# A change to a kernel

A Trainium2 kernel in Tile for eight cores. Each change is traced through the code before it is run; then its result is given, and at the end why.

## The inputs

From the reference program:

~~~python
D_MODEL = 2048
BATCH = 1
SEQ = 512
DEPTH = 2
SB_HEADS = 8
SB_HEAD_DIM = 128
SB_WIDTH = SB_HEADS * SB_HEAD_DIM
POOL_WINDOWS = (2, 4, 8, 16)
POOL_GROUPS = len(POOL_WINDOWS)
POOL_WIDTH = D_MODEL - SB_WIDTH
POOL_GROUP_DIM = POOL_WIDTH // POOL_GROUPS
MIX_WIDTH = SB_WIDTH + POOL_WIDTH
EVEN_IN = 4 * SB_WIDTH + 2 * POOL_WIDTH
BLOCK_Q = 128
RWKV_HEAD_DIM = 64
RWKV_HEADS = D_MODEL // RWKV_HEAD_DIM
DECAY_LORA = 96
ICLR_LORA = 96
GN_EPS = 64e-5
L2_EPS = 1e-12
LN_EPS = 1e-5
DEEPNORM_ALPHA = (2 * DEPTH) ** 0.25
DEEPNORM_BETA = (8 * DEPTH) ** -0.25
N_EVEN = (DEPTH + 1) // 2
N_ODD = DEPTH // 2
kernel_name = "hybrid_stickbreak_pool_rwkv7"
_drawn_inputs = setup_float32
def setup_float32(seed: int = 0) -> dict:
    key = jax.random.key(0)
    ks = list(jax.random.split(key, 32))
    f32 = jnp.float32
    def nrm(i, shape, scale):
        return scale * jax.random.normal(ks[i], shape, f32)
    def unif(i, shape, lo, hi):
        return jax.random.uniform(ks[i], shape, f32, lo, hi)
    D = D_MODEL
    H, N = RWKV_HEADS, RWKV_HEAD_DIM
    return {
        'x': nrm(0, (BATCH, SEQ, D), 1.0),
        'ev_w_in': nrm(1, (N_EVEN, D, EVEN_IN), D ** -0.5),
        'ev_w_pool': nrm(2, (N_EVEN, POOL_GROUPS, POOL_GROUP_DIM, POOL_GROUP_DIM), POOL_GROUP_DIM ** -0.5),
        'ev_pool_scale': 1.0 + nrm(3, (N_EVEN, POOL_WIDTH), 0.1),
        'ev_w_out': nrm(4, (N_EVEN, MIX_WIDTH, D), DEEPNORM_BETA * MIX_WIDTH ** -0.5),
        'od_mu': unif(5, (N_ODD, 6, D), 0.0, 1.0),
        'od_w_r': nrm(6, (N_ODD, D, D), D ** -0.5),
        'od_w_k': nrm(7, (N_ODD, D, D), D ** -0.5),
        'od_w_v': nrm(8, (N_ODD, D, D), D ** -0.5),
        'od_w_g': nrm(9, (N_ODD, D, D), D ** -0.5),
        'od_w0': unif(10, (N_ODD, D), -6.0, 1.0),
        'od_w1': nrm(11, (N_ODD, D, DECAY_LORA), D ** -0.5),
        'od_w2': nrm(12, (N_ODD, DECAY_LORA, D), 0.5 * DECAY_LORA ** -0.5),
        'od_a0': nrm(13, (N_ODD, D), 0.1),
        'od_a1': nrm(14, (N_ODD, D, ICLR_LORA), D ** -0.5),
        'od_a2': nrm(15, (N_ODD, ICLR_LORA, D), 0.5 * ICLR_LORA ** -0.5),
        'od_k_k': 0.85 + nrm(16, (N_ODD, D), 0.05),
        'od_k_a': 1.0 + nrm(17, (N_ODD, D), 0.05),
        'od_r_k': nrm(18, (N_ODD, H, N), 0.1),
        'od_gn_w': 1.0 + nrm(19, (N_ODD, D), 0.05),
        'od_gn_b': nrm(20, (N_ODD, D), 0.02),
        'od_w_o': nrm(21, (N_ODD, D, D), DEEPNORM_BETA * D ** -0.5),
        'ln_g': 1.0 + nrm(22, (DEPTH, D), 0.02),
        'ln_b': nrm(23, (DEPTH, D), 0.02),
    }
def setup_float32(seed=0):
    import zlib
    import numpy as np
    out = dict(_drawn_inputs(seed))
    spreads = {}
    factors = {'ev_pool_scale': 4.506,
     'od_w1': 8.0,
     'od_w2': 8.0,
     'od_a0': 8.0,
     'od_k_k': 38.881,
     'od_k_a': 6.398,
     'od_gn_w': 7.106,
     'od_gn_b': 26.939}
    for name, (base, spread) in spreads.items():
        noise = np.random.default_rng([zlib.crc32(name.encode()), seed]).standard_normal(out[name].shape)
        drawn = base * np.exp(spread * noise) if base else spread * noise
        out[name] = __import__('jax').numpy.asarray(drawn.astype(out[name].dtype))
    for name, factor in factors.items():
        out[name] = (out[name] * factor).astype(out[name].dtype)
    return out
def setup_inputs():
    return {k: jnp.asarray(v).astype(jnp.bfloat16) for k, v in setup_float32(0).items()}
~~~

## The kernel

This version passes the check below. Parts that the changes do not touch are left out, as marked.

~~~python
import math
from collections import deque
from contextlib import ExitStack
from concourse import mybir
import concourse.bass as bass
BF = mybir.dt.bfloat16
F32 = mybir.dt.float32
I32 = mybir.dt.int32
I16 = mybir.dt.int16
ACT = mybir.ActivationFunctionType
ALU = mybir.AluOpType
RG = [list(range(8))]
# ... lines 13 to 16 left out
ds = bass.ds
# ... lines 18 to 37 left out
def bc(ap, n):
    p, f = ap.shape
    return ap.unsqueeze(1).to_broadcast([p, n, f])
def kernel(tc, ins, outs):
    nc = tc.nc
    pid = nc.partition_id()
    V, S, G, T = nc.vector, nc.scalar, nc.gpsimd, nc.tensor
    with ExitStack() as es:
        cst = es.enter_context(tc.sbuf_pool(name="cst", bufs=1))
        ps = es.enter_context(tc.psum_pool(name="ps", bufs=1))
        def pt(dtype=F32, tag="ps", bufs=5):
            return ps.tile([128, 512] if dtype == F32 else [128, 1024], dtype, tag=tag, bufs=bufs, name="pst")
        def pj():
            return pt(F32, "pj", 3)
        def ag(o, i, stream):
            with tc.collective(replica_groups=RG, shared_outs=[o], sems=1, stream=stream) as cc:
                (r,) = cc.sems
                n = cc.remote_dma_broadcast_einops(o, i, remote_sem=r, repeat="R p f -> S p R f")
                cc.wait_inc(r, n, acquire=[o])
# ... lines 57 to 61 left out
        l0 = tc.sbuf_pool(name="l0", bufs=1)
        p0 = l0.__enter__()
        cnt = p0.tile([128, 16], F32, name="cnt")
        G.iota(cnt[:], pattern=[[1, 16]], base=1, channel_multiplier=0, allow_small_or_imprecise_dtypes=True)
        x = ins["x"][0]
        xr = cst.tile([128, 4, 2048], BF, tag="b0", name="xr")
        xview = x.rearrange("(a p) d -> p a d", p=128)
        win = ins["ev_w_in"][0].rearrange("(k p) n -> p k n", p=128)
        w4 = cst.tile([128, 4, 16, 128], BF, tag="b1", name="w4")
        wq, wk, wv, wga = [w4[:, i] for i in range(4)]
        wu = p0.tile([128, 16, 256], BF, name="wu")
        wgb = p0.tile([128, 16, 128], BF, name="wgb")
        grp = pid // 2
# ... lines 75 to 77 left out
        ldx(1)
        nc.sync.dma_start(out=wq, in_=win[:, :, ds(pid * 128, 128)])
        ldx(2)
# ... lines 81 to 88 stand in the diff
        rows = {}
        nrow = [0]
        def prm(name, src, n):
# ... lines 92 to 94 left out
        prm("mu", ins["od_mu"][0].rearrange("m (a f) -> (m a) f", a=2), 12)
        for nm in ["od_w0", "od_a0", "od_k_k", "od_k_a", "od_gn_w", "od_gn_b"]:
            prm(nm, ins[nm][:, :].rearrange("o (a f) -> (o a) f", a=2), 2)
        prm("od_r_k", ins["od_r_k"][0].flatten().rearrange("(a f) -> a f", a=2), 2)
        prm("g0", ins["ln_g"][0:1].rearrange("o (a f) -> (o a) f", a=2), 2)
        prm("b0", ins["ln_b"][0:1].rearrange("o (a f) -> (o a) f", a=2), 2)
        prm("ps", ins["ev_pool_scale"][0:1, :], 1)
        wpool = p0.tile([128, 2, 128], BF, name="wpool")
        nc.sync.dma_start(out=wpool[:], in_=ins["ev_w_pool"][0][0].rearrange("(i p) d -> p i d", p=128))
        gb = cst.tile([128, 2, 2, 256], BF, name="gb")
        for i, nm in enumerate(["ln_g", "ln_b"]):
            nc.sync.dma_start(out=gb[:, i, :, :], in_=ins[nm][:, :].unsqueeze(0).to_broadcast([128, 2, 256]))
        ident = cst.tile([128, 128], BF, name="ident")
# ... lines 108 to 112 left out
        G.affine_select(out=ident[:], in_=onesb[:], pattern=[[-1, 128]], compare_op=ALU.is_equal, fill=0.0, base=0, channel_multiplier=1)
        G.affine_select(out=ntri[:], in_=nones[:], pattern=[[-1, 128]], compare_op=ALU.is_ge, fill=0.0, base=0, channel_multiplier=1)
        xo = cst.tile([128, 4, 256], BF, name="xo")
        nc.sync.dma_start(out=xo[:], in_=xview[:, :, ds(pid * 256, 256)])
        wout = cst.tile([128, 16, 256], BF, tag="wo", name="wout")
        nc.sync.dma_start(out=wout[:], in_=ins["ev_w_out"][0].rearrange("(k p) n -> p k n", p=128))
        w1 = cst.tile([128, 2, 2, 96], BF, name="w1")
        nc.sync.dma_start(out=w1[:, 0, :, :], in_=ins["od_w1"][0].rearrange("(a p) n -> p a n", p=128))
        nc.sync.dma_start(out=w1[:, 1, :, :], in_=ins["od_a1"][0].rearrange("(a p) n -> p a n", p=128))
        w2 = cst.tile([96, 2, 256], BF, name="w2")
# ... lines 123 to 131 stand in the diff
            V.memset(tab[:, 2 * g:2 * g + 2, 3:4], float(2 ** (g + 1)))
        for k in range(1, 4):
            V.memset(tab[:, 2 * k:8, k - 1:k], 1.0)
        gsel = p0.tile([128, 4], F32, name="gsel")
        V.tensor_copy(gsel[:], tab[:, ds(pid, 1), :].rearrange("p a b -> p (a b)"))
# ... lines 137 to 139 left out
        xT = cst.tile([128, 16, 512], BF, tag="b2", name="xT")
        def trx(kt):
            pq = pt(BF)
            for a in range(4):
                T.transpose(pq[:, 128 * a:128 * a + 128], xr[:, a, 128 * kt:128 * kt + 128], ident[:])
            if kt % 2 == 0:
                V.tensor_copy(xT[:, kt, :], pq[:, 0:512])
            else:
                S.copy(xT[:, kt, :], pq[:, 0:512])
        oq = pj()
        ok = pj()
        def qk(o, w, r):
            for kt in r:
                T.matmul(o[:], w[:, kt, :], xT[:, kt, :], start=(kt == 0), stop=(kt == 15))
        for kt in range(8):
            trx(kt)
        qk(oq, wq, range(0, 8))
        for kt in range(8, 12):
            trx(kt)
        qk(oq, wq, range(8, 12))
        qk(ok, wk, range(0, 12))
        for kt in range(12, 16):
            trx(kt)
        qk(oq, wq, range(12, 16))
        qT = p0.tile([128, 512], BF, name="qT")
        S.activation(qT[:], oq[:], ACT.Copy, scale=128.0 ** -0.5)
        qk(ok, wk, range(12, 16))
        kT = p0.tile([128, 512], BF, name="kT")
        V.tensor_copy(kT[:], ok[:])
        def proj(w, c0=0):
            o = pj()
            for kt in range(16):
# ... lines 172 to 182 stand in the diff
            n = 512 - 128 * j
            z = pt()
            zp.append(z)
# ... lines 186 to 188 left out
            G.affine_select(out=d, in_=d, pattern=[[1, 128]], compare_op=ALU.is_gt, fill=0.0, base=0, channel_multiplier=-1)
        pooled = p0.tile([128, 2, 512], BF, name="pooled")
        def pool_group(i):
            uo = proj(wu, 128 * i)
            u = p0.tile([128, 512], F32, name="u")
            acc = p0.tile([128, 512], F32, name="accA")
            acc2 = p0.tile([128, 512], F32, name="accB")
            V.tensor_copy(u[:], uo[:])
            V.tensor_copy(acc[:, 0:1], u[:, 0:1])
            V.tensor_tensor(acc[:, 1:512], u[:, 1:512], u[:, 0:511], ALU.add)
            cur, nxt = acc, acc2
            for k in range(1, 4):
                sh = 2 ** k
                V.tensor_copy(nxt[:, 0:sh], cur[:, 0:sh])
                V.scalar_tensor_tensor(nxt[:, sh:512], cur[:, 0:512 - sh], gsel[:, k - 1:k], cur[:, sh:512], ALU.mult, ALU.add)
                cur, nxt = nxt, cur
# ... lines 205 to 211 stand in the diff
            z = zp[j]
            T.matmul(z[:, 0:n], ntri[:], sp[:, j, 128 * j:512], start=False, stop=(j == 3), skip_group_check=True)
            for j2 in range(j + 1, 4):
                T.matmul(z[:, 128 * (j2 - j):n], nones[:], sp[:, j2, 128 * j2:512], start=False, stop=(j2 == 3), skip_group_check=True)
# ... lines 216 to 227 stand in the diff
        V.scalar_tensor_tensor(sg[:, 0, :], th[:], 1.0, ga[:], ALU.add, ALU.mult)
# ... lines 229 to 234 stand in the diff
        V.tensor_copy(par[:], pp[:, 0:32])
        def pc(name, j=0):
            r = rows[name] + j
# ... lines 238 to 249 left out
        gbp = proj(wgb)
        mx = pj()
        for i in range(2):
            T.matmul(mx[:], wpool[:, i, :], pooled[:, i, :], start=(i == 0), stop=(i == 1))
        th2 = p0.tile([128, 512], F32, name="th2")
# ... lines 255 to 261 stand in the diff
        kac = derive("od_k_a", 2, -0.5, 1.0, ALU.mult, ALU.add)
        nkk = derive("od_k_k", 2, -0.5, None, ALU.mult)
        gwh = derive("od_gn_w", 2, 0.5, None, ALU.mult)
        gbh = derive("od_gn_b", 2, 0.5, None, ALU.mult)
        gneps = cst.tile([128, 1], F32, name="gneps")
        G.memset(gneps[:], GN_EPS)
# ... lines 268 to 275 left out
        for t, v in ((bones, 1.0), (boneh, 0.5), (bonem, 1.0 / 64)):
            G.memset(t[:], 0.0)
            G.memset(t[0:64, 0:64], v)
            G.memset(t[64:128, 64:128], v)
        V.tensor_tensor(cmat[:], ident[:], bonem[:], ALU.subtract)
        ones32 = cst.tile([128, 128], F32, name="ones32")
        G.memset(ones32[:], 1.0)
        ip = cst.tile([128, 32], I32, name="ip")
        jf = cst.tile([128, 32], I32, name="jf")
        G.iota(ip[:], pattern=[[0, 32]], base=0, channel_multiplier=1)
        G.iota(jf[:], pattern=[[1, 32]], base=0, channel_multiplier=0)
        V.tensor_scalar(ip[:], ip[:], 31, None, ALU.bitwise_and)
        gtl = cst.tile([128, 2, 32], F32, name="gtl")
        V.tensor_tensor(gtl[:, 0, :], ip[:], jf[:], ALU.is_gt)
        V.tensor_tensor(gtl[:, 1, :], jf[:], ip[:], ALU.is_gt)
# ... lines 291 to 296 left out
        mstr = cst.tile([128, 32], I16, name="mstr")
        V.tensor_scalar(mstr[:], yy[:, 1, :], 1.0, None, ALU.is_ge)
        ge = cst.tile([128, 6, 32], F32, name="ge")
        lvlL = cst.tile([128, 5, 32], I16, name="lvlL")
        for k in range(6):
            V.tensor_scalar(ge[:, k, :], yy[:, 0, :], float(2 ** k), None, ALU.is_ge)
        V.tensor_tensor(lvlL[:], ge[:, 0:5, :], ge[:, 1:6, :], ALU.subtract)
# ... lines 304 to 316 stand in the diff
        def out_proj_ln(pool, nm, phases, w, resid, stream):
            yp = [pt() for _ in range(4)]
            nph = len(phases)
# ... lines 320 to 331 left out
            s = pool.tile([128, 4, 256], F32, tag="lp", name=nm + "s")
            st = pool.tile([128, 8], F32, name=nm + "st")
            junk = pool.tile([128, 256], F32, name=nm + "junk")
            for a in range(4):
                V.scalar_tensor_tensor(s[:, a, :], resid[:, a, :], ALPHA, yp[a][:, 0:256], ALU.mult, ALU.add, accum_out=st[:, a:a + 1])
                S.activation(junk[:], s[:, a, :], ACT.Square, accum_out=st[:, 4 + a:5 + a])
            sta = pool.tile([128, 8, 8], F32, name=nm + "sta")
            ag(sta[:], st[:], stream)
            tot = pool.tile([128, 8], F32, name=nm + "tot")
            V.tensor_reduce(tot[:], sta[:].rearrange("p r f -> p f r"), mybir.AxisListType.X, ALU.add)
            V.tensor_scalar(tot[:], tot[:], 1.0 / 2048, None, ALU.mult)
            m2 = pool.tile([128, 4], F32, name=nm + "m2")
            V.tensor_tensor(m2[:], tot[:, 0:4], tot[:, 0:4], ALU.mult)
            V.scalar_tensor_tensor(m2[:], tot[:, 4:8], LN_EPS, m2[:], ALU.add, ALU.subtract)
            rs = pool.tile([128, 4], F32, name=nm + "rs")
            S.activation(rs[:], m2[:], ACT.Abs_reciprocal_sqrt)
            return s, tot, rs
        phases = [[((lambda a, r=r, i=i: mixT[i][:, r, 128 * a:128 * a + 128]), 8 * i + r) for r in range(8)] for i in range(2)]
        s0, tot0, rs0 = out_proj_ln(p0, "y0", phases, wout, xo, "c")
        xn = cst.tile([128, 4, 256], BF, name="xn")
        pq2 = [pt(BF) for _ in range(2)]
        for a in range(4):
            V.tensor_scalar(xn[:, a, :], s0[:, a, :], tot0[:, a:a + 1], rs0[:, a:a + 1], ALU.subtract, ALU.mult)
            for j in range(2):
                T.transpose(pq2[j][:, 128 * a:128 * a + 128], xn[:, a, 128 * j:128 * j + 128], ident[:])
        xc = cst.tile([128, 2, 512], BF, name="xc")
        xx = cst.tile([128, 2, 512], BF, name="xx")
        for j in range(2):
            S.activation(xc[:, j, :], pq2[j][:, 0:512], ACT.Identity, scale=pc("g0", j), bias=pc("b0", j))
# ... lines 361 to 363 left out
        p1 = es.enter_context(tc.sbuf_pool(name="l1", bufs=1))
        lp = p1.tile([128, 8, 2, 64], F32, tag="lp", name="lp")
        V.memset(lp[96:128, :, :, :], 0.0)
        for i in range(2):
            h = pt()
            for j in range(2):
                T.matmul(h[0:96, :], w1[:, i, j, :], xc[:, j, :], start=(j == 0), stop=False)
                T.matmul(h[0:96, :], w1m[:, i, j, :], xx[:, j, :], start=False, stop=(j == 1))
            S.copy(lp[0:96, :, i, :], h[0:96, :].rearrange("p (s t) -> p s t", s=8))
        lr = cst.tile([128, 8, 128], F32, tag="lr", name="lr")
# ... lines 374 to 380 stand in the diff
            mks[nm] = mk
        def ag2(o, i, stream):
            with tc.collective(replica_groups=RG, shared_outs=[o], sems=2, stream=stream) as cc:
# ... lines 384 to 386 left out
        def mix_ag(nm, stream, tag):
            gath[nm] = cst.tile([128, 2, 8, 512], BF, tag=tag, name="g_" + nm)
            ag2(gath[nm][:], mks[nm][:], stream)
        ls = p1.tile([128, 128], F32, name="ls")
# ... lines 391 to 410 stand in the diff
            T.matmul(h[:], w2[:, i, 128 * j:128 * j + 128], lha[0:96, :, 64 * i:64 * i + 64], start=True, stop=True)
            return h
        def f2(nm, dt=F32, tag=None):
            return p1.tile([128, 2, 512], dt, tag=tag or nm, name=nm)
        def c4(ap):
            return ap.rearrange("p (c t) -> p c t", c=4)
        cs = p1.tile([128, 2, 4, 129], F32, name="cs")
        ep = p1.tile([128, 2, 4, 129], F32, name="ep")
        em = f2("em")
        tha = f2("tha")
        KQ, BT, K2, RT = [f2(n, BF) for n in ("KQ", "BT", "K2", "RT")]
        V.memset(cs[:, :, :, 0:1], 0.0)
        tham, kme = f2("tham"), f2("kme")
        dg = p1.tile([128, 2, 3, 128], BF, name="dg")
        for j in range(2):
            hw = lora(0, j)
            tw = p1.tile([128, 512], F32, tag="tw", bufs=2, name="tw")
            S.activation(tw[:], hw[:], ACT.Tanh, scale=0.5, bias=w0h[j])
            ha = lora(1, j)
            S.activation(tha[:, j, :], ha[:], ACT.Tanh, scale=0.5, bias=a0h[j])
            for c in range(4):
                V.tensor_tensor_scan(cs[:, j, c, 1:129], ones32[:], tw[:, 128 * c:128 * c + 128], 0.0, ALU.add, ALU.add)
            S.activation(ep[:, j, :, :], cs[:, j, :, :], ACT.Exp, scale=-C0)
            S.activation(c4(em[:, j, :]), cs[:, j, :, 1:129], ACT.Exp, scale=C0)
            V.scalar_tensor_tensor(tham[:, j, :], tha[:, j, :], 1.0, em[:, j, :], ALU.add, ALU.mult)
            km = p1.tile([128, 512], F32, tag="km", name="km")
            S.activation(km[:], tha[:, j, :], ACT.Identity, scale=kah[j], bias=kac[j])
            V.tensor_tensor(kme[:, j, :], km[:], em[:, j, :], ALU.mult)
# ... lines 439 to 446 stand in the diff
            for i in r:
                T.matmul(o[:], w[:, 2 * (i % 8) + i // 8, 128 * j:128 * j + 128], g[:, i // 8, i % 8, :], start=(i == 0), stop=(i == 15))
        kp = [pj(), pj()]
        kq2 = [p1.tile([128, 512], BF, name="kq2%d" % j) for j in range(2)]
        rn = [p1.tile([128, 512], F32, name="rn%d" % j) for j in range(2)]
        un = [p1.tile([128, 512], F32, name="un%d" % j) for j in range(2)]
        def sumsq(j):
            ss = pt()
            T.matmul(ss[:], bones[:], kq2[j][:], start=True, stop=True)
            S.activation(rn[j][:], ss[:], ACT.Abs_reciprocal_sqrt)
        def kprep(j):
            V.scalar_tensor_tensor(un[j][:], rn[j][:], 1e12, kp[j][:], ALU.min, ALU.mult)
            V.scalar_tensor_tensor(BT[:, j, :], un[j][:], nkk[j], tham[:, j, :], ALU.mult, ALU.mult)
            V.scalar_tensor_tensor(c4(KQ[:, j, :]), c4(un[j][:]), pc("od_k_k", j), ep[:, j, :, 0:128], ALU.mult, ALU.mult)
        projT("k", 0, kp[0], range(8))
        projT("k", 1, kp[1], range(8))
        projT("k", 0, kp[0], range(8, 16))
        S.activation(kq2[0][:], kp[0][:], ACT.Square, scale=pc("od_k_k", 0))
        V.tensor_tensor(K2[:, 0, :], kp[0][:], kme[:, 0, :], ALU.mult)
        sumsq(0)
        kprep(0)
        projT("k", 1, kp[1], range(8, 16))
        S.activation(kq2[1][:], kp[1][:], ACT.Square, scale=pc("od_k_k", 1))
        V.tensor_tensor(K2[:, 1, :], kp[1][:], kme[:, 1, :], ALU.mult)
        Vt = p1.tile([128, 4, 256], BF, name="Vt")
        Z = cst.tile([128, 4, 4, 128], BF, tag="lr", name="Z")
        WY = p1.tile([128, 4, 4, 128], BF, tag="lp", name="WY")
        BPt = p1.tile([128, 3, 256], BF, name="BPt")
        KPt = p1.tile([128, 3, 256], BF, name="KPt")
        vT = f2("vT", BF)
# ... lines 477 to 496 stand in the diff
            for c in range(4):
                T.transpose(pq[:, 128 * c:128 * c + 128], KQ[:, j, 128 * c:128 * c + 128], ident[:])
            S.copy(Z[:, 2 * j:2 * j + 2, :, 0:64], pq[:, 0:512].rearrange("p (c q d) -> p q c d", c=4, q=2))
            yield
        def decayed(j):
            for src, dst in ((BT, BPt), (K2, KPt)):
                o = pt()
                for c in range(3):
                    T.matmul(o[:, 128 * c:128 * c + 128], src[:, j, 128 * c:128 * c + 128], dg[:, j, c, :], start=True, stop=True)
                S.copy(dst[:, :, 128 * j:128 * j + 128], o[:, 0:384].rearrange("p (c d) -> p c d", c=3))
                yield
        def score(dst, L, Rr, j, op):
            for q in range(2):
                o = pt()
                for c in range(4):
                    sl = slice(128 * c, 128 * c + 128)
                    T.matmul(o[:, sl], L[64 * q:64 * q + 64, j, sl], Rr[64 * q:64 * q + 64, j, sl], start=True, stop=True)
                d = dst[:, 2 * j + q, :, 0:128]
                S.copy(d, c4(o[:]))
                G.affine_select(out=d, in_=d, pattern=[[0, 4], [1, 128]], compare_op=op, fill=0.0, base=0, channel_multiplier=-1)
                yield
        def akv(j):
            o = pt()
            for q in range(2):
                for c in range(4):
                    T.matmul(o[:, 256 * q + 64 * c:256 * q + 64 * c + 64], AkT[:, 2 * j + q, c, :], Vt[:, c, 64 * (2 * j + q):64 * (2 * j + q) + 64], start=True, stop=True)
            S.copy(Z[:, 2 * j:2 * j + 2, :, 64:128], o[:].rearrange("p (q c d) -> p q c d", q=2, c=4))
            yield
        def rproj(j):
            o = pj()
            for i in range(4):
                projT("r", j, o, range(4 * i, 4 * i + 4))
                if i == 3:
                    V.tensor_tensor(c4(RT[:, j, :]), c4(o[:]), ep[:, j, :, 1:129], ALU.mult)
                yield
        sgl = f2("sgl", F32, "tham")
        def gproj(j):
            o = pj()
            for i in range(4):
                projT("g", j, o, range(4 * i, 4 * i + 4))
                if i == 3:
                    tg = p1.tile([128, 512], F32, tag="tw", bufs=2, name="tg")
                    S.activation(tg[:], o[:], ACT.Tanh, scale=0.5)
                    V.scalar_tensor_tensor(sgl[:, j, :], tg[:], 1.0, o[:], ALU.add, ALU.mult)
                yield
        gB = f2("gB", F32, "kme")
        def bonus(j):
            rk = p1.tile([128, 512], BF, name="rk")
            V.scalar_tensor_tensor(rk[:], RT[:, j, :], pc("od_r_k", j), K2[:, j, :], ALU.mult, ALU.mult)
            o = pt()
            T.matmul(o[:], boneh[:], rk[:], start=True, stop=True)
# ... lines 548 to 619 stand in the diff
            o = pt()
            ov = p32(o)
            for u in range(8):
                T.matmul(ov[32:64, u, :], TTj[32:64, u, :], X5[32:64, u, :], start=True, stop=True)
            for u in range(8):
                for b in (0, 2):
                    s, s1 = slice(32 * b, 32 * b + 32), slice(32 * b + 32, 32 * b + 64)
                    T.matmul(ov[s, u, :], X5[s1, u, :], TTj[s1, u, :], start=True, stop=True)
            V.tensor_copy(t11[32:64, :, 0:32], ov[32:64, :, :])
            S.copy(Tf[0:32, :, 32:64], ov[0:32, :, :])
            V.tensor_copy(Tf[64:96, :, 96:128], ov[64:96, :, :])
            yield
# ... lines 632 to 638 stand in the diff
            o = pt()
            o6v = o[:].rearrange("p (u d) -> p u d", u=8)
            for u in range(8):
                T.matmul(o6v[0:64, u, :], X6[64:128, u, :], Tf[64:128, u, 64:128], start=True, stop=True)
            S.copy(Tf[0:64, 0:4, 64:128], o6v[0:64, 0:4, :])
            V.tensor_copy(Tf[0:64, 4:8, 64:128], o6v[0:64, 4:8, :])
            yield
        Mt = p1.tile([128, 2, 2, 64], BF, name="Mt")
        Sst = p1.tile([128, 2, 4, 64], BF, name="Sst")
        QT = p1.tile([128, 2, 4, 128], BF, name="QT")
        oT = f2("oT", BF, "K2")
        mo1 = f2("mo1", BF, "RT")
        oO, oN = [None, None], [None, None]
        def hsl(h):
            return slice(64 * h, 64 * h + 64)
        def tz(j):
            for q in range(2):
                o = pt()
                for c in range(4):
                    T.matmul(o[:, 128 * c:128 * c + 128], TT[j][:, 4 * q + c, :], Z[:, 2 * j + q, c, :], start=True, stop=True)
                if q == 0:
                    S.copy(WY[:, :, 2 * j + q, :], c4(o[:]))
                else:
                    V.tensor_copy(WY[:, :, 2 * j + q, :], c4(o[:]))
                yield
        def trans(j):
            o = pt()
            for c in (1, 2):
                for q in range(2):
                    h = 2 * j + q
                    oo = o[64 * q:64 * q + 64, 64 * c:64 * c + 64]
                    T.matmul(oo, WY[:, c, h, 0:64], BPt[:, c, hsl(h)], start=True, stop=False)
                    T.matmul(oo, ident[64 * q:64 * q + 64, 64 * q:64 * q + 64], dg[64 * q:64 * q + 64, j, c, 64 * q:64 * q + 64], start=False, stop=True)
            V.tensor_copy(Mt[:, j, :, :], o[:, 64:192].rearrange("p (c d) -> p c d", c=2))
            o = pt()
            oN[j] = o
            for c in range(3):
                for q in range(2):
                    h = 2 * j + q
                    oo = o[64 * q:64 * q + 64, 64 * c:64 * c + 64]
                    T.matmul(oo, KPt[:, c, hsl(h)], Vt[:, c, hsl(h)], start=(c == 0), stop=False, skip_group_check=True)
                    T.matmul(oo, BPt[:, c, hsl(h)], WY[:, c, h, 64:128], start=False, stop=(c == 0), skip_group_check=True)
            V.tensor_copy(Sst[:, j, 1, :], o[:, 0:64])
            yield
        def qtm(j):
            o = pt()
            for c in range(1, 4):
                for q in range(2):
                    h = 2 * j + q
                    T.matmul(o[64 * q:64 * q + 64, 128 * c:128 * c + 128], WY[:, c, h, 0:64], RbT[:, h, c, :], start=True, stop=True)
            V.tensor_tensor(QT[:, j, 1:4, :], o[:, 128:512].rearrange("p (c t) -> p c t", c=3), RT[:, j, 128:512].rearrange("p (c t) -> p c t", c=3), ALU.add)
            yield
# ... lines 691 to 697 left out
        def omain(j):
            o = pj()
            oO[j] = o
            for c in range(4):
                sl = slice(128 * c, 128 * c + 128)
                for q in range(2):
                    h = 2 * j + q
                    oo = o[64 * q:64 * q + 64, sl]
                    T.matmul(oo, Vt[:, c, hsl(h)], RkT[:, h, c, 0:128], start=(c == 0), stop=False, skip_group_check=True)
# ... lines 707 to 710 left out
                if c % 2:
                    yield
        def ostate(j):
            o = oO[j]
            for c in range(1, 4):
                for q in range(2):
                    s = slice(64 * q, 64 * q + 64)
                    T.matmul(o[s, 128 * c:128 * c + 128], Sst[s, j, c, :], QT[s, j, c, :], start=False, stop=True, skip_group_check=True)
            yield
        fill = deque()
        def run(*gens):
            for g in gens:
                for _ in g:
                    pass
        def pump(n):
            while n > 0 and fill:
                try:
                    next(fill[0])
                    n -= 1
                except StopIteration:
                    fill.popleft()
# ... lines 732 to 751 stand in the diff
                try:
                    next(g)
                    pump(2)
# ... lines 755 to 764 stand in the diff
        for j in range(2):
            run(ostate(j))
            S.copy(oT[:, j, :], oO[j][:])
            V.scalar_tensor_tensor(gB[:, j, :], gB[:, j, :], gbh[j], sgl[:, j, :], ALU.add, ALU.mult)
        for j in range(2):
            oc = pj()
            T.matmul(oc[:], cmat[:], oT[:, j, :], start=True, stop=True)
            o2 = p1.tile([128, 512], BF, tag="o2", bufs=2, name="o2")
            S.activation(o2[:], oc[:], ACT.Square)
            av = p1.tile([128, 512], F32, tag="un%d" % j, name="av")
            V.scalar_tensor_tensor(av[:], oc[:], gwh[j], sgl[:, j, :], ALU.mult, ALU.mult)
            vr = pj()
            T.matmul(vr[:], bonem[:], o2[:], start=True, stop=True)
            rr = p1.tile([128, 512], F32, tag="rn%d" % j, name="rr")
            S.activation(rr[:], vr[:], ACT.Abs_reciprocal_sqrt, bias=gneps[:, 0:1])
            V.tensor_tensor(av[:], av[:], rr[:], ALU.mult)
            V.tensor_tensor(mo1[:, j, :], av[:], gB[:, j, :], ALU.add)
        ag2(ogt[:], mo1[:], "i")
        phases = [[((lambda a, r=r, j=j: og[j][:, r, 128 * a:128 * a + 128]), 2 * r + j) for r in range(8)] for j in range(2)]
        s1, tot1, rs1 = out_proj_ln(p1, "y1", phases, wl["od_w_o"], x1r, "c")
        fo = p1.tile([128, 4, 256], BF, tag="KQ", name="fo")
        fa = cst.tile([128, 8, 1024], BF, tag="b2", name="fa")
        for a in range(4):
            V.tensor_scalar(s1[:, a, :], s1[:, a, :], tot1[:, a:a + 1], rs1[:, a:a + 1], ALU.subtract, ALU.mult)
            V.tensor_tensor(s1[:, a, :], s1[:, a, :], gb[:, 0, 1, :], ALU.mult)
            V.tensor_tensor(fo[:, a, :], s1[:, a, :], gb[:, 1, 1, :], ALU.add)
        ag(fa[:], fo[:].rearrange("p a f -> p (a f)"), "k")
# ... lines 792 to 794 left out
~~~

## The check

Each version is built for the chip and then run in the instruction-level simulator with its race detector on. The run must end, and the outputs must be finite and agree with the reference within bounds. A version can fail by a data race, a semaphore race, a deadlock, NaN or inf, wrong values, a read of memory that it has not written, or a refusal by the build. The simulator fills memory that was never written with NaN and refuses most reads of bytes that still belong to an earlier tile. Tile gives a tile its slot at its first write; tiles of one tag take their slots in the order in which the code first writes them, while other ready work may be reordered; a deadlock over slots is found when the kernel is built.

## Change 1, to the kernel above

~~~diff
--- before.py
+++ after.py
@@ -81,8 +81,8 @@
         nc.sync.dma_start(out=wk, in_=win[:, :, ds(pid * 128 + 1024, 128)])
         ldx(3)
         nc.sync.dma_start(out=wv, in_=win[:, :, ds(pid * 128 + 2048, 128)])
+        nc.sync.dma_start(out=wga, in_=win[:, :, ds(pid * 128 + 3072, 128)])
         nc.sync.dma_start(out=wu[:], in_=win[:, :, ds(grp * 256 + 4096, 256)])
-        nc.sync.dma_start(out=wga, in_=win[:, :, ds(pid * 128 + 3072, 128)])
         nc.sync.dma_start(out=wgb[:], in_=win[:, :, ds(pid * 128 + 5120, 128)])
         prow = cst.tile([32, 128], BF, name="prow")
         V.memset(prow[:], 0.0)
@@ -123,9 +123,10 @@
         nc.sync.dma_start(out=w2[:, 0, :], in_=ins["od_w2"][0])
         nc.sync.dma_start(out=w2[:, 1, :], in_=ins["od_a2"][0])
         wl = {}
-        for nm in ["od_w_k", "od_w_v", "od_w_r", "od_w_g"]:
-            wl[nm] = cst.tile([128, 16, 256], BF, name="t_" + nm)
-            nc.sync.dma_start(out=wl[nm][:], in_=ins[nm][0].rearrange("(k p) n -> p k n", p=128))
+        def ldw(eng, nm, tag=None):
+            wl[nm] = cst.tile([128, 16, 256], BF, tag=tag or "t_" + nm, name="t_" + nm)
+            eng.dma_start(out=wl[nm][:], in_=ins[nm][0].rearrange("(k p) n -> p k n", p=128))
+        ldw(nc.sync, "od_w_k")
         tab = p0.tile([128, 8, 4], F32, name="tab")
         V.memset(tab[:], 0.0)
         for g in range(4):
@@ -172,11 +173,13 @@
                 T.matmul(o[:], w[:, kt, c0:c0 + 128], xT[:, kt, :], start=(kt == 0), stop=(kt == 15))
             return o
         vv = p0.tile([128, 4, 128], BF, name="vv")
-        o = pj()
+        vt0 = p0.tile([128, 512], BF, name="vt0")
+        o = proj(wv)
+        V.tensor_copy(vt0[:], o[:])
+        pq = pt(BF)
         for a in range(4):
-            for kt in range(16):
-                T.matmul(o[:, 128 * a:128 * a + 128], xT[:, kt, 128 * a:128 * a + 128], wv[:, kt, :], start=(kt == 0), stop=(kt == 15))
-        V.tensor_copy(vv[:].rearrange("p a d -> p (a d)"), o[:])
+            T.transpose(pq[:, 128 * a:128 * a + 128], vt0[:, 128 * a:128 * a + 128], ident[:])
+        S.copy(vv[:].rearrange("p a d -> p (a d)"), pq[:, 0:512])
         zp = []
         sp = p0.tile([128, 4, 512], BF, name="sp")
         for j in range(4):
@@ -205,7 +208,11 @@
             V.tensor_tensor(nxt[:, 0:16], cur[:, 0:16], cnt[:], ALU.mult)
             V.tensor_tensor(pooled[:, i, 0:16], nxt[:, 0:16], u[:, 0:16], ALU.subtract)
             V.scalar_tensor_tensor(pooled[:, i, 16:512], cur[:, 16:512], rw, u[:, 16:512], ALU.mult, ALU.subtract)
-        pool_group(0)
+        mo = p0.tile([128, 2, 512], BF, name="mo")
+        th = p0.tile([128, 512], F32, name="th")
+        sg = p0.tile([128, 2, 512], F32, name="sg")
+        ga = proj(wga)
+        S.activation(th[:], ga[:], ACT.Tanh, scale=0.5)
         wt = p0.tile([128, 4, 512], BF, name="wt")
         for j in range(4):
             n = 512 - 128 * j
@@ -216,12 +223,6 @@
             S.activation(wt[:, j, 128 * j:512], z[:, 0:n], ACT.Exp)
             d = wt[:, j, 128 * j:128 * j + 128]
             G.affine_select(out=d, in_=d, pattern=[[1, 128]], compare_op=ALU.is_gt, fill=0.0, base=0, channel_multiplier=-1)
-        pool_group(1)
-        mo = p0.tile([128, 2, 512], BF, name="mo")
-        th = p0.tile([128, 512], F32, name="th")
-        sg = p0.tile([128, 2, 512], F32, name="sg")
-        ga = proj(wga)
-        S.activation(th[:], ga[:], ACT.Tanh, scale=0.5)
         oa = pj()
         for j in range(4):
             T.matmul(oa[:, 128 * j:512], vv[:, j, :], wt[:, j, 128 * j:512], start=(j == 0), stop=(j == 3), skip_group_check=True)
@@ -229,6 +230,8 @@
         V.scalar_tensor_tensor(mo[:, 0, :], oa[:], 0.5, sg[:, 0, :], ALU.mult, ALU.mult)
         mixT = [p0.tile([128, 8, 512], BF, name="mixT%d" % i) for i in range(2)]
         ag(mixT[0][:], mo[:, 0, :], "a")
+        pool_group(0)
+        pool_group(1)
         pp = pt(BF)
         T.transpose(pp[:, 0:32], prow[:], ident[0:32, 0:32])
         par = cst.tile([128, 32], F32, name="par")
@@ -255,7 +258,11 @@
         S.activation(th2[:], gbp[:], ACT.Tanh, scale=0.5)
         V.scalar_tensor_tensor(sg[:, 1, :], th2[:], 1.0, gbp[:], ALU.add, ALU.mult)
         V.scalar_tensor_tensor(mo[:, 1, :], mx[:], psh, sg[:, 1, :], ALU.mult, ALU.mult)
-        ag(mixT[1][:], mo[:, 1, :], "b")
+        with tc.manual_schedule(engines={mybir.EngineType.Pool}):
+            ag(mixT[1][:], mo[:, 1, :], "b")
+            ldw(G, "od_w_v")
+            ldw(G, "od_w_r")
+            ldw(G, "od_w_g")
         w0h = derive("od_w0", 2, 0.5, None, ALU.mult)
         a0h = derive("od_a0", 2, 0.5, None, ALU.mult)
         kah = derive("od_k_a", 2, 0.5, None, ALU.mult)
@@ -304,13 +311,16 @@
         lvU0 = cst.tile([128, 32], I16, name="lvU0")
         V.tensor_scalar(ge[:, 0, :], yy[:, 1, :], 2.0, None, ALU.is_ge)
         V.tensor_tensor(lvU0[:], mstr[:], ge[:, 0, :], ALU.subtract)
+        NTb = [cst.tile([128, 8, 128], BF, name="NTb%d" % j) for j in range(2)]
+        mstrb = cst.tile([128, 32], BF, name="mstrb")
+        V.tensor_copy(mstrb[:], mstr[:])
         NTp = [cst.tile([128, 8, 32], BF, name="NTp%d" % j) for j in range(2)]
         Tp = [cst.tile([128, 8, 32], BF, name="Tp%d" % j) for j in range(2)]
         TTp = [cst.tile([128, 8, 32], BF, name="TTp%d" % j) for j in range(2)]
         T11 = [cst.tile([64, 8, 64], BF, name="T11%d" % j) for j in range(2)]
         TT = [cst.tile([128, 8, 128], BF, name="TT%d" % j) for j in range(2)]
         for j in range(2):
-            G.memset(NTp[j][:], 0.0)
+            G.memset(NTb[j][:], 0.0)
             G.tensor_copy(TTp[j][:], bc(Ip[:], 8))
             G.memset(T11[j][:], 0.0)
             G.memset(TT[j][:], 0.0)
@@ -374,7 +384,7 @@
         gath = {}
         mks = {}
         def mix(nm, m):
-            mk = p1.tile([128, 2, 512], BF, tag="mk", bufs=3, name="mk_" + nm)
+            mk = p1.tile([128, 2, 512], BF, tag="mk", bufs=4, name="mk_" + nm)
             for j in range(2):
                 V.tensor_scalar(mk[:, j, :], xx[:, j, :], mu(m, j), None, ALU.mult)
                 V.tensor_tensor(mk[:, j, :], mk[:, j, :], xc[:, j, :], ALU.add)
@@ -391,20 +401,22 @@
         lh = p1.tile([128, 128], BF, name="lh")
         lha = cst.tile([128, 8, 128], BF, name="lha")
         with tc.manual_schedule(engines={mybir.EngineType.Pool}):
+            mix("k", 2)
+            gath["k"] = cst.tile([128, 2, 8, 512], BF, tag="b0", name="g_k")
+            ag(gath["k"][:, 0], mks["k"][:, 0, :], "e0")
             a2a(lr[:], lp[:].rearrange("p s i t -> p s (i t)"), "d")
-            mix("k", 2)
-            mix_ag("k", "e", "b0")
+            ag(gath["k"][:, 1], mks["k"][:, 1, :], "e1")
             V.tensor_reduce(ls[:], lr[:].rearrange("p r f -> p f r"), mybir.AxisListType.X, ALU.add)
             S.activation(lh[:, 0:64], ls[:, 0:64], ACT.Tanh)
             V.tensor_copy(lh[:, 64:128], ls[:, 64:128])
+            mix("v", 3)
+            mix("r", 0)
+            mix("g", 5)
             ag(lha[:], lh[:], "d")
-            mix("v", 3)
             mix_ag("v", "f", "b1")
-            mix("r", 0)
             mix_ag("r", "g", "b2")
-        mix("g", 5)
-        wl["od_w_o"] = cst.tile([128, 16, 256], BF, tag="wo", name="t_od_w_o")
-        nc.sync.dma_start(out=wl["od_w_o"][:], in_=ins["od_w_o"][0].rearrange("(k p) n -> p k n", p=128))
+            ldw(G, "od_w_o", "wo")
+            mix_ag("g", "h", "b0")
         x1r = cst.tile([128, 4, 256], F32, name="x1r")
         def lora(i, j):
             h = pt()
@@ -439,8 +451,8 @@
         for j in range(2):
             for c in range(3):
                 G.tensor_scalar(dg[:, j, c, :], ident[:], ep[:, j, c, 128:129], 1.0, ALU.mult, ALU.mult)
-        G.tensor_tensor(x1r[:], xn[:], bc(gb[:, 0, 0, :], 4), ALU.mult)
-        G.tensor_tensor(x1r[:], x1r[:], bc(gb[:, 1, 0, :], 4), ALU.add)
+        V.tensor_tensor(x1r[:], xn[:], bc(gb[:, 0, 0, :], 4), ALU.mult)
+        V.tensor_tensor(x1r[:], x1r[:], bc(gb[:, 1, 0, :], 4), ALU.add)
         def projT(nm, j, o, r):
             w = wl["od_w_" + nm]
             g = gath[nm]
@@ -477,20 +489,18 @@
         AkT = p1.tile([128, 4, 4, 128], BF, tag="em", name="AkT")
         RbT = p1.tile([128, 4, 4, 128], BF, tag="tha", name="RbT")
         RkT = p1.tile([128, 4, 4, 129], BF, tag="cs", name="RkT")
-        def vproj(a):
+        def vproj(j):
             o = pj()
-            g = gath["v"]
-            for kt in range(16):
-                T.matmul(o[:, 0:256], g[:, kt // 8, kt % 8, 128 * a:128 * a + 128], wl["od_w_v"][:, 2 * (kt % 8) + kt // 8, :], start=(kt == 0), stop=(kt == 15))
-                if kt % 4 == 3:
-                    if kt == 15:
-                        S.copy(Vt[:, a, :], o[:, 0:256])
-                    yield
+            for i in range(4):
+                projT("v", j, o, range(4 * i, 4 * i + 4))
+                if i == 3:
+                    S.copy(vT[:, j, :], o[:])
+                yield
         def vtrans(j):
             pq = pt(BF)
             for c in range(4):
-                T.transpose(pq[:, 128 * c:128 * c + 128], Vt[:, c, 128 * j:128 * j + 128], ident[:])
-            S.copy(vT[:, j, :], pq[:, 0:512])
+                T.transpose(pq[:, 128 * c:128 * c + 128], vT[:, j, 128 * c:128 * c + 128], ident[:])
+            V.tensor_copy(Vt[:, :, 128 * j:128 * j + 128], pq[:, 0:512].rearrange("p (c d) -> p c d", c=4))
             yield
         def kqtrans(j):
             pq = pt(BF)
@@ -548,72 +558,59 @@
             V.tensor_tensor(gB[:, j, :], o[:], vT[:, j, :], ALU.mult)
             yield
         def inverse(j):
-            NT, Tj, TTj, Tf, t11 = NTp[j], Tp[j], TTp[j], TT[j], T11[j]
-            NT6 = p1.tile([64, 8, 64], BF, name="NT6%d" % j)
-            NT5 = p1.tile([128, 8, 32], BF, name="NT5%d" % j)
+            NT, Nb, Tj, TTj, Tf, t11 = NTp[j], NTb[j], Tp[j], TTp[j], TT[j], T11[j]
+            NTf = p1.tile([128, 8, 128], BF, name="NTf%d" % j)
             X1 = p1.tile([128, 8, 32], BF, name="X1%d" % j)
             X6 = p1.tile([128, 8, 64], BF, name="X6%d" % j)
+            sl4 = [slice(32 * b, 32 * b + 32) for b in range(4)]
             def p32(t):
                 return t[:, 0:256].rearrange("p (u d) -> p u d", u=8)
-            def kq(t, q, a, n):
-                return t[64 * q:64 * q + 64, j, a:a + n]
+            def diag():
+                for s in sl4[0:2]:
+                    V.tensor_copy(Tf[s, :, s], TTj[s, :, :])
+                for s in sl4[2:4]:
+                    S.copy(Tf[s, :, s], TTj[s, :, :])
             oq = [pt(), pt()]
-            od = [o[:, 0:128].rearrange("p (u d) -> p u d", u=4) for o in oq]
-            o5 = [o[:, 128:256].rearrange("p (u d) -> p u d", u=4) for o in oq]
-            o6 = [o[:, 256:512].rearrange("p (u d) -> p u d", u=4) for o in oq]
-            for c in range(4):
-                for b in range(4):
-                    for q in range(2):
-                        T.matmul(od[q][32 * b:32 * b + 32, c, :], kq(BT, q, 128 * c + 32 * b, 32), kq(KQ, q, 128 * c + 32 * b, 32), start=True, stop=True)
-            for q in range(2):
-                V.copy_predicated(TTj[:, 4 * q:4 * q + 4, :], bc(lvU0[:], 4), od[q])
-            V.transpose(Tj[:].rearrange("p u d -> p (u d)"), TTj[:].rearrange("p u d -> p (u d)"))
-            for q in range(2):
-                V.copy_predicated(NT[:, 4 * q:4 * q + 4, :], bc(mstr[:], 4), od[q])
-            yield
-            for c in range(4):
-                for b in (0, 2):
-                    for q in range(2):
-                        T.matmul(o5[q][32 * b:32 * b + 32, c, :], kq(BT, q, 128 * c + 32 * b, 32), kq(KQ, q, 128 * c + 32 * b + 32, 32), start=True, stop=True)
             for c in range(4):
                 for q in range(2):
-                    T.matmul(o6[q][0:64, c, :], kq(BT, q, 128 * c, 64), kq(KQ, q, 128 * c + 64, 64), start=True, stop=True)
-            for q in range(2):
-                for b in (0, 2):
-                    S.copy(NT5[32 * b:32 * b + 32, 4 * q:4 * q + 4, :], o5[q][32 * b:32 * b + 32, :, :])
-                S.copy(NT6[:, 4 * q:4 * q + 4, :], o6[q][0:64, :, :])
+                    h = slice(64 * q, 64 * q + 64)
+                    T.matmul(oq[q][:, 128 * c:128 * c + 128], BT[h, j, 128 * c:128 * c + 128], KQ[h, j, 128 * c:128 * c + 128], start=True, stop=True)
+            S.copy(NTf[:, 0:4, :], c4(oq[0][:]))
+            V.tensor_copy(NTf[:, 4:8, :], c4(oq[1][:]))
+            yield
+            for s in sl4:
+                V.tensor_copy(NT[s, :, :], NTf[s, :, s])
+            V.copy_predicated(TTj[:], bc(lvU0[:], 8), NT[:])
+            V.transpose(Tj[:].rearrange("p u d -> p (u d)"), TTj[:].rearrange("p u d -> p (u d)"))
+            for s in sl4:
+                V.tensor_tensor(Nb[s, :, s], NT[s, :, :], bc(mstrb[s, :], 8), ALU.mult)
+            diag()
             yield
             for k in range(1, 5):
                 o = pt()
                 ov = p32(o)
                 for u in range(8):
-                    for b in range(4):
-                        s = slice(32 * b, 32 * b + 32)
-                        T.matmul(ov[s, u, :], NT[s, u, :], Tj[s, u, :], start=True, stop=True)
+                    T.matmul(ov[:, u, :], Nb[:, u, :], Tj[:, u, :], start=True, stop=True)
                 S.copy(X1[:], ov)
                 yield
                 o = pt()
                 ov = p32(o)
                 for u in range(8):
-                    for b in range(4):
-                        s = slice(32 * b, 32 * b + 32)
-                        T.matmul(ov[s, u, :], TTj[s, u, :], X1[s, u, :], start=True, stop=True)
+                    T.matmul(ov[:, u, :], Tf[:, u, :], X1[:, u, :], start=True, stop=True)
                 V.copy_predicated(Tj[:], bc(lvlL[:, k, :], 8), ov)
                 V.transpose(TTj[:].rearrange("p u d -> p (u d)"), Tj[:].rearrange("p u d -> p (u d)"))
+                diag()
                 yield
             for b in range(2):
                 s = slice(32 * b, 32 * b + 32)
                 G.tensor_copy(t11[s, :, s], Tj[s, :, :])
-            for b in range(4):
-                s = slice(32 * b, 32 * b + 32)
-                G.tensor_copy(Tf[s, :, s], TTj[s, :, :])
             X5 = X1
             o = pt()
             ov = p32(o)
             for u in range(8):
                 for b in (0, 2):
                     s, s1 = slice(32 * b, 32 * b + 32), slice(32 * b + 32, 32 * b + 64)
-                    T.matmul(ov[s1, u, :], NT5[s, u, :], Tj[s, u, :], start=True, stop=True)
+                    T.matmul(ov[s1, u, :], NTf[s, u, s1], Tj[s, u, :], start=True, stop=True)
             S.copy(X5[32:64, :, :], ov[32:64, :, :])
             V.tensor_copy(X5[96:128, :, :], ov[96:128, :, :])
             yield
@@ -632,7 +629,7 @@
             o = pt()
             o6v = o[:].rearrange("p (u d) -> p u d", u=8)
             for u in range(8):
-                T.matmul(o6v[64:128, u, :], NT6[:, u, :], t11[:, u, :], start=True, stop=True)
+                T.matmul(o6v[64:128, u, :], NTf[0:64, u, 64:128], t11[:, u, :], start=True, stop=True)
             S.copy(X6[64:128, 0:4, :], o6v[64:128, 0:4, :])
             V.tensor_copy(X6[64:128, 4:8, :], o6v[64:128, 4:8, :])
             yield
@@ -732,20 +729,15 @@
         sumsq(1)
         i0, i1 = inverse(0), inverse(1)
         next(i0)
-        next(i0)
         kprep(1)
-        mix_ag("g", "h", "b0")
-        fill.extend([kqtrans(0), decayed(0), score(AkT, K2, KQ, 0, ALU.is_gt)])
-        pump(5)
         next(i0)
         next(i1)
         next(i1)
-        fill.extend([kqtrans(1), decayed(1), score(AkT, K2, KQ, 1, ALU.is_gt)])
-        fill.extend([vproj(a) for a in range(4)] + [vtrans(0), vtrans(1), akv(0), akv(1)])
+        fill.extend([kqtrans(0), kqtrans(1), score(AkT, K2, KQ, 0, ALU.is_gt), score(AkT, K2, KQ, 1, ALU.is_gt)])
+        fill.extend([vproj(0), vproj(1), vtrans(0), vtrans(1), akv(0), akv(1), decayed(0), decayed(1)])
         fill.extend([rproj(0), rproj(1)])
         for j in range(2):
             fill.extend([score(RbT, BT, RT, j, ALU.is_ge), score(RkT, K2, RT, j, ALU.is_ge), bonus(j)])
-        fill.extend([gproj(0), gproj(1)])
         live = [i0, i1]
         while live:
             for g in list(live):
@@ -755,10 +747,16 @@
                 except StopIteration:
                     live.remove(g)
         pump(1000)
-        run(tz(0), tz(1), trans(0), qtm(0), trans(1), qtm(1))
+        fill.extend([gproj(0), gproj(1)])
+        run(tz(0), tz(1))
+        pump(2)
+        run(trans(0), qtm(0), trans(1), qtm(1))
         for c in (1, 2):
             run(chain(0, c), chain(1, c))
+            pump(2)
             run(omain(c - 1))
+            pump(1)
+        pump(1000)
         ogt = cst.tile([128, 2, 8, 512], BF, tag="b1", name="ogt")
         og = [ogt[:, j] for j in range(2)]
         ocp = [None, None]
~~~

### Trace

1. Hunks in order.
 - The `wga` load moves ahead of `wu`.
 - `ldw` is introduced; `od_w_k` stays on sync.
 - V is projected transposed: `vt0` (p0), one more `pj`, one `pt(BF)`, four transposes into `vv`.
 - `ga`, `th`, `mo`, `sg` move before the `wt` loop. `pool_group(0)` and `pool_group(1)` move after `ag(mixT[0][:], ...)`.
 - `ag(mixT[1])` and three `ldw(G, ...)` enter a Pool manual block.
 - `NTb` (two) and `mstrb` are added to cst; the memset of `NTp` becomes one of `NTb`.
 - `mk` goes from 3 to 4 bufs.
 - The gather of k splits over streams "e0" and "e1"; the gathers of v, r, g and the `od_w_o` load enter the second block; g reuses tag "b0".
 - `x1r` moves to VectorE.
 - `vproj`/`vtrans` are rewritten.
 - `inverse` uses full 128-wide products, `NTf` replacing `NT5` and `NT6`.
 - The fill order and the `pump` calls change.

2. V in layer 0. `proj(wv)` gives [channel, token], since `w[:, kt, 0:128]` is the stationary operand. Block a=0 transposes `vt0[:, 0:128]` to [token, channel] at columns 0:128 of `pq`; a=3 fills 384:512. `vv[:, j, :]` is used with contraction over tokens, so the layout matches. `pq` takes one of 5 "ps" slots and the four `z` tiles take the others. `vt0` is written by `V.tensor_copy` before the transposes read it. Closed.

3. PSUM of tag "pj" with `ga` moved. `ga` lives until `V.scalar_tensor_tensor(sg[:, 0, :], th[:], 1.0, ga[:], ...)`; `oa` is the second live tile. The `uo` tiles now come after both. Three slots suffice. `pooled` is still written before `T.matmul(mx[:], ... pooled[:, i, :] ...)`. Each `u`/`acc` name is reused by the second `pool_group` only after its readers, as one tag in code order.

4. Does the reuse of "b0" by `g_g` deadlock? Its gather is traced before the reads of `gath["k"]`. Its first write must wait for all of `projT("k", ...)`. These need e0, e1 and `od_w_k`; code on the way needs `lha`. All of those Pool steps precede the g gather in the block. Before the last `projT("k", 1, kp[1], range(8, 16))` stand `sumsq(0)` and `kprep(0)`, on TensorE, ScalarE and VectorE; they read `ep`, `tham`, `kp`, `rn`. The Pool-written `dg` is read only by `decayed` and `trans`, later. `x1r` is on VectorE and reads `xn` and `gb` only. No cycle on one core; across cores the readiness of g depends on the same earlier collectives. Four `mk` buffers hold k, v, r, g at once, so the early `mix("g", 5)` needs no release.

5. The halves of k. `gath["k"][:, 0]` is [128, 8, 512] and the input [128, 512], the shape used for `mixT`. `projT` reads `g[:, i // 8, i % 8, :]`: i=0..7 from half 0, i=8..15 from half 1. All bytes are written. Tags "b1", "b2", "wo" last held `w4`, `xT`, `wout`, whose last reads precede in layer 0.

6. `vproj(j)`: i=0 runs kt 0..3 with start at 0, i=3 runs 12..15 with stop at 15, then copies into `vT[:, j, :]`. `vtrans` turns chunk c into `Vt[:, c, 128j:128j+128]`. `akv` and `bonus` stand later in `fill`.

7. `inverse`. With q=1, c=2 the product lands at u=6 of `NTf`, the previous index 4q+c. `NT` is filled by four quadrant copies `NTf[s, :, s]`, so its lost memset is covered. `Nb` is zeroed by Pool, then its diagonal blocks take `NT` times `mstrb`; both SBUF inputs start in the same quadrant. `Tf` is zeroed, and `diag()` puts `TTj` on the diagonal, so `Nb[:, u, :]` and `Tf[:, u, :]` as stationary operands reproduce the four 32-row products. k=1 reads the `Tf` from before the loop; k=4 is followed by the last `diag()`, which replaces the removed Pool copies. `NTf[s, u, s1]` for b=0 is rows 0:32, columns 32:64, as `NT5` was; `NTf[0:64, u, 64:128]` is the former `NT6`. Values agree.

8. `pump` and "pj". After `tz`: gproj(0) parts 0, 1. At c=1: parts 2, 3; then `omain(0)` takes a slot; `pump(1)` drops gproj(0) and starts gproj(1). At c=2: parts 1, 2, `omain(1)`, part 3. At most `oO[0]`, `oO[1]` and one gproj tile are live: three of three. `pump(1000)` finishes before `sgl` is used.

9. Space: does cst plus p1 still fit? The Trainium skill's SBUF page gives 224 KiB less 16 KiB for descriptors, about 208 KiB, or 212992 bytes. Bytes per partition, from printed allocations only.
 - cst, large: b0, b1, b2 49152; wo 8192; four `wl` 32768; gb, xo 4096; w1, w2 1792; xn, xc, xx 6144; lr 4096; lha 2048; x1r 4096. Sum 112384.
 - cst, inverse: NTb 4096, NTp 1024, Tp 1024, TTp 1024, T11 2048, TT 4096. Sum 13312.
 - cst, small: prow 256, ident 256, par 128, gneps 32, ones32 512, ip and jf 256, gtl 256, mstr 64, ge 768, lvlL 320, lvU0 64, mstrb 64. Sum 2976. cst: 128672.
 - p1: lp 4096; mk 8192; ls, lh 768; cs, ep 8256; em, tha 8192; KQ, BT, K2, RT 8192; tham, kme 8192; dg 1536; tw 4096; km 2048; kq2 2048; rn, un 8192; Vt 2048; BPt, KPt 3072; vT 2048; rk 1024. Sum 72000.
 - p1, rest: NTf 4096, X1 1024, X6 2048, Mt 512, Sst 1024, QT 2048, o2 2048, y1 statistics and junk 1408. Sum 14208. p1: 86208.

10. Total 214880, which is 1888 above 212992. The tags merged already (Z in lr; WY and y1s in lp; AkT, RbT, RkT, sgl, gB, oT, mo1, fo, av, rr) are counted once. Left-out tiles such as `bones`, `cmat`, `yy`, `w1m` only add. The earlier version, by the same list, is smaller by 4096 + 64 + 2048 + 1024 = 7232, at 207648, leaving about 5,200 for the left-out ones; it fits under the same limit. The lines closing p0 are left out; if p0 stayed open the sum would only grow.

11. Weighing. Dataflow, slots, PSUM and collective order show no fault; the riskiest order is g into "b0", closed by the Pool-free path of `projT("k", 1, ...)`. The space sum is over a limit known only as about 208 KiB, and no release inside p1 lowers it. The forecast is a refusal at allocation. The remaining doubt is the exact limit of the allocator.

Verdict before the run: the build refuses it (chance of passing: 36 in 100).

### Result

The version was refused by the build.

~~~text
ValueError: Not enough space for pool "l1" with 84.1875 kb per partition, max_allocated=0 in MemoryType.SB. There was 79.25 kb per partition left
Pool allocated at kernel.py:436
~~~

## Trying a fix

Steps 9 and 10 found this fault: the 86208 bytes counted for p1 are the message's 84.1875 kb. Pool "l1" has 79.25 kb, or 81152 bytes, so 5056 must go. Dead slots of exactly the right sizes, un0, un1, kq20 and kq21, can hold `NTf` and `X6`.

~~~diff
--- before.py
+++ after.py
@@ -560,7 +560,7 @@
         def inverse(j):
             NT, Nb, Tj, TTj, Tf, t11 = NTp[j], NTb[j], Tp[j], TTp[j], TT[j], T11[j]
-            NTf = p1.tile([128, 8, 128], BF, name="NTf%d" % j)
+            NTf = p1.tile([128, 8, 128], BF, tag="un%d" % j, name="NTf%d" % j)
             X1 = p1.tile([128, 8, 32], BF, name="X1%d" % j)
-            X6 = p1.tile([128, 8, 64], BF, name="X6%d" % j)
+            X6 = p1.tile([128, 8, 64], BF, tag="kq2%d" % j, name="X6%d" % j)
             sl4 = [slice(32 * b, 32 * b + 32) for b in range(4)]
             def p32(t):
~~~

The merges save 4096 and 2048 bytes: "l1" falls to 80064, or 78.1875 kb, 1088 bytes inside its room. `kprep(0)` precedes the first step of `inverse(0)`, and `kprep(1)` that of `inverse(1)`; `sumsq(j)` ends `kq2`. `av` comes after both inverses, so no slot cycle arises. What remains is a fault that the refusal hid, chiefly the gather of g into "b0" or the split gather of k. Chance of passing: 77 in 100.

The patched version passed the check.

The pass confirms that the two merges fit "l1" and that the gather of g into "b0" and the split gather of k, which the refusal hid, hold in the check; the patched version was not run on a chip. The patch cures the fault that the build reported. It gives up separate buffers: the first writes of `NTf` and `X6` wait for the readers of `un` and `kq2`. `km`, dead by then, could hold one `NTf` too.

## Why change 1 failed

A pool must fit whole in what the open pools leave; the message shows this rule, and the SBUF page's roughly 208 KiB per partition agrees. Before the change 2176 bytes were spare. It added 7232: in `cst`, `NTb` 4096 and `mstrb` 64; in `p1`, the fourth `mk` buffer 2048 and `NTf` a net 1024 over `NT6` and `NT5`.

On a chip. The build refuses this version, so no program exists and nothing reaches a chip.

The trace in hindsight. Steps 9 and 10 decided it. The printed `cst` tiles recount to 128672; at a limit of about 208 KiB, the 81152 left implies about 131,700 in use, so the left-out tiles hold about 3,000.

Step 1 is false in "the gathers of v, r, g and the `od_w_o` load enter the second block": those of v and r stood there already, and only that of g and the load enter. It is also false in "one more `pj`": the replaced code took one `pj` for V as well, so that count does not change.

Step 10 rested on left-out lines for "it fits under the same limit"; the result settles this, with 2176 spare rather than the full 5,200 or so. The exact limit of the allocator is not printed; the message gives the space left, which fits a limit of about 208 KiB. The order into "b0" and the PSUM slots, steps 4 and 8, could not run in the refused version; the patched version keeps both and passed, which bears them out.

To carry over. When a change adds buffers or larger tiles to SBUF pools that are open together, add up each pool by tag and buffer count in bytes per partition, and hold the sum against the roughly 208 KiB usable.
